# A change to a kernel

A Trainium2 kernel in raw Bass. Each change is traced through the code before it is run; then its result is given, and at the end why.

## The inputs

From the reference program:

~~~python
D_MODEL = 1024
BATCH = 1
SEQ = 512
DEPTH = 2
RW_HEADS = 8
RW_HEAD_DIM = 64
RW_WIDTH = RW_HEADS * RW_HEAD_DIM
RW_DECAY_RANK = 64
RW_ICLR_RANK = 64
RW_GATE_RANK = 128
RW_COLS = 3 * RW_WIDTH + RW_DECAY_RANK + RW_ICLR_RANK + RW_GATE_RANK
RW_GN_EPS = 64e-5
RET_HEADS = 4
RET_QK_DIM = 64
RET_V_DIM = 128
RET_QK_WIDTH = RET_HEADS * RET_QK_DIM
RET_V_WIDTH = RET_HEADS * RET_V_DIM
RET_COLS = 2 * RET_QK_WIDTH + 2 * RET_V_WIDTH
RET_CHUNK = 128
ROPE_BASE = 10000.0
SG_GROUPS = 4
SG_CHUNK = 128
SG_WIDTH = 512
SG_GROUP_DIM = SG_WIDTH // SG_GROUPS
SG_COLS = 2 * SG_WIDTH
N_BRANCH = 3
BRANCH_WIDTH = 512
GATE_COLS = N_BRANCH * D_MODEL
IN_COLS = RW_COLS + RET_COLS + SG_COLS + GATE_COLS
D_FF = 2816
CONV_WIDTH = 3
EPS = 1e-6
N_HEADS = 4
HEAD_DIM = 64
BR_WIDTH = N_HEADS * HEAD_DIM
N_BRANCH_2 = 5
N_MEM = 256
ROPE_THETA = 10000.0
Q_BLOCK = 128
DSA_TOPK_MAX = 256
IDX_HEADS = 4
IDX_DIM = 32
KV_LATENT = 128
NSA_KV_DIM = 64
CMP_LEN = 32
CMP_STRIDE = 16
def setup_inputs(seed=0):
    out = dict(first_inputs(seed))
    for name, value in second_inputs(seed + 1).items():
        if name != "x":
            out[name + "_2"] = value
    return out
def setup_inputs(seed=0):
    import zlib
    import numpy as np
    out = dict(_drawn_inputs(seed))
    spreads = {}
    factors = {'rw_w_up': 8.0,
     'rw_a0': 4.8,
     'rw_k_k': 4.971,
     'rw_k_a': 4.233,
     'rw_lnx_g': 4.426,
     'rw_lnx_b': 8.0,
     'sg_ln_g': 5.07,
     'sg_ln_b': 8.0,
     'ffn_conv_b': 3.88,
     'norm_g_2': 3.821,
     'kv_norm_2': 8.0,
     'nsa_pe_k_2': 8.0,
     'nsa_pe_v_2': 3.962,
     'nsa_wc1_k_2': 2.726,
     'nsa_wc2_k_2': 2.73,
     'mem_norm_2': 8.0,
     'final_norm_2': 2.788}
    for name, (base, spread) in spreads.items():
        noise = np.random.default_rng([zlib.crc32(name.encode()), seed]).standard_normal(out[name].shape)
        drawn = base * np.exp(spread * noise) if base else spread * noise
        out[name] = jnp.asarray(drawn.astype(out[name].dtype))
    for name, factor in factors.items():
        out[name] = (out[name] * factor).astype(out[name].dtype)
    return out
~~~

## The kernel

This version passes the check below. Parts that the changes do not touch are left out, as marked.

~~~python
from contextlib import ExitStack, contextmanager
import numpy as np
import concourse.bass as bass
import concourse.mybir as mybir
F32 = mybir.dt.float32
F32R = mybir.dt.float32r
I32 = mybir.dt.int32
ALU = mybir.AluOpType
ACT = mybir.ActivationFunctionType
AX = mybir.AxisListType
P = 128
T = 512
# ... lines 13 to 16 left out
NCH = T // CH
# ... lines 18 to 28 left out
    at, out = 0, {}
# ... lines 30 to 93 left out
class Own:
    def __init__(self, engine, sem):
        self.engine, self.sem, self.n = engine, sem, 0
# ... lines 97 to 101 left out
    def tell(self, sem):
        self.settle()
        self.engine.sem_inc(sem, 1)
# ... lines 105 to 112 left out
    sems = {name: stack.enter_context(nc.semaphore(f"{name}_{side}")) for name in names if not (landed and name in LANDED)}
# ... lines 114 to 122 left out
def slot(core, s, width):
    return core.slots[:, s * width:(s + 1) * width]
def load_ahead(sp, sems, core, split, unit, blocks, landed):
    sp.wait_ge(sems["split"], split)
    for n in range(RING):
        sp.dma_start(slot(core, n, blocks * P), unit(n)).then_inc(landed[n], 16)
def stream(sp, sems, core, unit, count, blocks=KD, ring=RING, freed="split", ahead=False):
# ... lines 130 to 142 left out
def high_part(act, sems, core, s, half):
    width = s[1]
    act.copy(core.wh[:, half, 0:width], slot(core, s[0], s[1])[:, 0:width]).then_inc(sems["rounded"], 1)
def low_part(dve, sems, core, s, half):
    width = s[1]
    dve.tensor_tensor(core.wl[:, half, 0:width], slot(core, s[0], s[1])[:, 0:width],
                      core.wh[:, half, 0:width].bitcast(F32), ALU.subtract).then_inc(sems["split"], 1)
# ... lines 150 to 156 left out
def first_high(act, sems, core, raw, tile=0):
    act.copy(core.wh[:, tile, 0:FIRST * P], raw[:, 0:FIRST * P]).then_inc(sems["first_rounded"], 1)
def other_high(act, sems, core, raw, tile=0):
    act.copy(core.wh[:, tile, FIRST * P:KD * P], raw[:, FIRST * P:KD * P]).then_inc(sems["rounded"], 1)
def first_low(dve, sems, core, raw, tile=0):
    dve.wait_ge(sems["first_rounded"], 1)
    at = slice(0, FIRST * P)
    dve.tensor_tensor(core.wl[:, tile, at], raw[:, at], core.wh[:, tile, at].bitcast(F32), ALU.subtract).then_inc(sems["first_split"], 1)
def other_low(dve, sems, core, raw, tile=0):
    dve.wait_ge(sems["rounded"], tile + 1)
    at = slice(FIRST * P, KD * P)
    dve.tensor_tensor(core.wl[:, tile, at], raw[:, at], core.wh[:, tile, at].bitcast(F32), ALU.subtract).then_inc(sems["split"], 1)
def await_first(pe, sems, k, tile=0):
# ... lines 170 to 172 left out
        pe.wait_ge(sems["split"], tile + 1)
# ... lines 174 to 184 left out
        .then_inc(sems["split"], 1)
# ... lines 186 to 195 left out
        pe.wait_ge(sems["split"], n + 1)
# ... lines 197 to 199 left out
def three_passes(pe, bank, core, half, h_ready=None, firsts=None, first=0):
# ... lines 201 to 205 left out
        mm = block_passes(pe, bank, core, half, k, core.hh[:, k, :], core.hl[:, k, :], k == 0, k == KD - 1)
# ... lines 207 to 211 left out
def project(pe, sems, core, count, h_ready=None, first=0):
    def tile(s, split, evacuated, h_ready=None):
        if h_ready is None:
            pe.wait_ge(sems["split"], split)
# ... lines 216 to 259 left out
def spread_root(pe, sems, core, first=0, bank=7):
    for c in range(NCH):
        mm = pe.matmul(core.banks[bank][:, c * CH:(c + 1) * CH], core.by_token[:, first + c:first + c + 1].to_broadcast([P, P]),
                       core.eye[:, :], start=True, stop=True)
    mm.then_inc(sems["spread"], 1)
OPENING = ["spread", "root_ready", "u_rounded", "u_split", *FIRSTS]
def opening_round(act, sems, core, gain, high, first=0):
# ... lines 267 to 286 left out
def start_loads(sp, sems, core, start, unit):
    def x(n):
        sp.dma_start(core.x[:, 2 * n:2 * n + 2, :], start.x[:, 2 * n:2 * n + 2, :]).then_inc(sems[f"x{n}"], 16)
    def weights(n):
        sp.dma_start(slot(core, n, KD * P), unit(n)).then_inc(sems[LANDED[n]], 16)
# ... lines 292 to 347 left out
def opening_split(dve, sems, core, gain, high, low, first=0):
    if first:
        dve.sem_inc(sems["split"], 1)
# ... lines 351 to 362 left out
def norm_scale(dve, sems, own, x, root, gain, out, tiles=KD):
# ... lines 364 to 407 left out
def rwkv(nc, core, layer, b, units, loads, y, landed, first_gates, first, start=None):
    par, small, con, banks = core.par, core.small, core.con, core.banks
# ... lines 410 to 457 left out
        at = CONST1[name] + l * RCH
# ... lines 459 to 468 left out
    with phase(nc, *LANDED, "projected", "evacuated", "scaled", "mixed", "rounded", "split", *NORM, *OPENING, "params", "x_spilled",
# ... lines 470 to 472 left out
               "own", "own_act", *(START if start is not None else ()), landed=landed) as (block, sems):
        @block.sync
        def _(sp):
# ... lines 476 to 493 left out
                sp.wait_ge(sems["split"], s - RING + 1)
                load(s)
                spill(s - 6)
            sp.wait_ge(sems["split"], count - 2)
# ... lines 498 to 508 left out
        def _(pe):
# ... lines 510 to 517 left out
                    pe.wait_ge(sems["split"], s + 1)
# ... lines 519 to 544 left out
            def lora_product(j):
                lo, m = 64 * (j % 2), j // 2
# ... lines 547 to 652 left out
                        pe.wait_ge(sems["y_out"], 2 * c)
# ... lines 654 to 716 left out
                    pe.wait_ge(sems["y_out"], 4 * (g - 1))
# ... lines 718 to 747 left out
        def _(act):
# ... lines 749 to 768 left out
            def product(j):
                m = j // 2 if j < 8 else j % 4
                act.wait_ge(sems["prep_mm"], j + 1)
                bank = banks[2 + j % 6][:, :]
# ... lines 773 to 828 left out
                steps(("tail", n))
# ... lines 830 to 860 left out
        def _(pool):
# ... lines 862 to 869 left out
        def _(dve):
            own = Own(dve, sems["own"])
# ... lines 872 to 884 left out
            for s in range(RW_TILES):
                bank = tile_bank(s)[:, :]
# ... lines 887 to 990 left out
                dve.tensor_copy(y[:, 0:2, t], banks[6][:, 0:P].rearrange("p (i n) -> p i n", i=2)).then_inc(sems["y_out"], 1)
                dve.tensor_copy(y[:, 2:4, t], second_kind(banks[6])).then_inc(sems["y_half"], 1)
                dve.wait_ge(sems["y_half"], c + 1)
                dve.tensor_tensor(y[:, 2:4, t], y[:, 2:4, t], second_kind(banks[7]), ALU.add).then_inc(sems["y_out"], 1)
# ... lines 995 to 1038 left out
            dve.wait_ge(sems["y_out"], 2 * NRC)
# ... lines 1040 to 1049 left out
class Extra:
    def __init__(self, unit, first, count, slots, banks, staging, early=(), first_slot=0, kept=None):
        self.unit, self.first, self.count, self.banks, self.staging = unit, first, count, banks, staging
# ... lines 1053 to 1055 left out
    def bank(self, t):
# ... lines 1057 to 1078 left out
def extra_transfers(sp, sems, core, e, begun=False, spilled=0, before_last=None):
# ... lines 1080 to 1085 left out
        sp.wait_ge(sems["split"], t - RING + 1)
# ... lines 1087 to 1095 left out
def extra_products(pe, sems, core, e, name):
    for n in range(e.pe_at, min(e.pe_at + e.blocks[name], KD * e.count)):
        t, k = divmod(n, KD)
        if k == 0:
            pe.wait_ge(sems["split"], t + 1)
            if t >= len(e.banks):
                pe.wait_ge(sems["evacuated"], t - len(e.banks) + 1)
        mm = block_passes(pe, e.bank(t)[:, :], core, t % 2, k, core.hh[:, k, :], core.hl[:, k, :], k == 0, k == KD - 1)
        if k == KD - 1:
            mm.then_inc(sems["projected"], 1)
    e.pe_at += e.blocks[name]
def extra_high(act, sems, core, e, t):
    if t < e.count:
        if t < e.skip:
            act.wait_ge(e.early[t][1], e.early[t][2])
        else:
            act.wait_ge(sems[LANDED[(t - e.skip) % RING]], 16 * (1 + (t - e.skip) // RING))
        if t >= 2:
            act.wait_ge(sems["projected"], t - 1)
        act.copy(core.wh[:, t % 2, 0:KD * P], e.raw(core, t)).then_inc(sems["rounded"], 1)
def extra_evacuations(act, sems, core, e, name):
    while e.act_at < e.done.get(name, 0):
        t = e.act_at
        act.wait_ge(sems["projected"], t + 1)
        if t >= 2 and not e.keeps(t):
            act.wait_ge(sems[SPILLED[t % 2]], 16 * (t // 2))
        act.copy(e.stage(t), e.bank(t)[:, :]).then_inc(sems["evacuated"], 1)
        e.act_at += 1
def extra_highs(act, sems, core, e, name):
    while e.high_at < e.done.get(name, 0):
        extra_high(act, sems, core, e, e.high_at + 2)
        e.high_at += 1
# ... lines 1128 to 1131 left out
            .then_inc(sems["split"], 1)
def extra_lows(dve, sems, core, e, name):
    while e.dve_at < e.done.get(name, 0):
        extra_low(dve, sems, core, e, e.dve_at + 2)
        e.dve_at += 1
def branches(nc, core, b, y_rw, y, y_sg, e, first_gates):
    con, banks, ident, par, small = core.con_b, core.banks, core.ident, core.par, core.small_b
# ... lines 1139 to 1150 left out
    with phase(nc, *EXTRA, "tables", "qk_landed", "v_landed", "sv_landed", "su_landed", "g_landed", "small_landed", "mean_mm",
# ... lines 1152 to 1156 left out
        def _(sp):
# ... lines 1158 to 1181 left out
        def _(pe):
# ... lines 1183 to 1224 left out
            for c in range(NCH):
# ... lines 1226 to 1228 left out
                if c < NCH - 1:
                    for h in range(4):
                        m, lo = h // 2, 64 * (h % 2)
# ... lines 1232 to 1235 left out
                    pe.wait_ge(sems["y_out"], 2 * c)
                for half in range(2):
                    for m in range(2):
                        h, lo = 2 * m + half, 64 * half
# ... lines 1240 to 1275 left out
        def _(act):
# ... lines 1277 to 1316 left out
                    act.copy(y[:, half::2, c * CH:(c + 1) * CH], wide(banks[(1, 7)[half]][:, 0:256], 2)).then_inc(sems["y_out"], 1)
# ... lines 1318 to 1351 left out
        def _(dve):
            own = Own(dve, sems["own"])
            scale = 64 ** -0.5
# ... lines 1355 to 1376 left out
                dve.wait_ge(sems["y_out"], 2 * (c + 1))
# ... lines 1378 to 1400 left out
                    dve.tensor_tensor(wide(b["scores"][:, c, :], 4)[:, h::2, :], wide(banks[2 + 2 * (c % 2) + h][:, 0:256], 2),
                                      wide(table("ret_decay", 512), 4)[:, h::2, :], ALU.mult).then_inc(sems["score_out"], 1)
# ... lines 1403 to 1405 left out
                    extra_lows(dve, sems, core, e, ("scores", 1))
# ... lines 1407 to 1420 left out
            bias = small[:, SMALL1B["sg_b"]:SMALL1B["sg_b"] + 512].rearrange("p (n o i) -> p n o i", n=4, o=1).to_broadcast([P, 4, NCH, P])
# ... lines 1422 to 1448 left out
                    extra_lows(dve, sems, core, e, (("scores", 3), ("y", 1))[c])
# ... lines 1450 to 1468 left out
def merge(nc, core, layer, gates, branch, out_units, ys, highs, lows, blocks, merged, gate, part, following, stored, reload, loads=(), ahead=None, last_stored=None):
    n_br = len(ys)
    kept = stored.shape[2]
    own = n_br - kept
    per = own + 1
    count = KD * per
    banks, x = core.banks, core.x
# ... lines 1476 to 1479 left out
    with nc.sbuf_tensor(f"squares{core.count}", [P, 3, T], F32) as core.squares, \
# ... lines 1481 to 1484 left out
        def width(n):
# ... lines 1486 to 1492 left out
        def _(sp):
# ... lines 1494 to 1511 left out
                sp.wait_ge(sems["split"], n - RING + 1)
# ... lines 1513 to 1523 left out
        def _(pe):
# ... lines 1525 to 1527 left out
                    pe.wait_ge(sems["split"], n + 1)
# ... lines 1529 to 1547 left out
                pe.wait_ge(sems["split"], n + 1)
# ... lines 1549 to 1563 left out
        def _(act):
# ... lines 1565 to 1614 left out
        def _(dve):
# ... lines 1616 to 1619 left out
                                      ALU.subtract).then_inc(sems["split"], 1)
# ... lines 1621 to 1679 left out
def ffn(nc, core, up_units, down_units, conv, high, low, landed, following, loads, rope=None, final=None, ahead=None):
    par, banks, x = core.par, core.banks, core.x
# ... lines 1682 to 1685 left out
    with nc.sbuf_tensor(f"squares{core.count}", [P, 3, T], F32) as core.squares, \
# ... lines 1687 to 1689 left out
        def width(n):
# ... lines 1691 to 1697 left out
        def _(sp):
# ... lines 1699 to 1701 left out
                sp.wait_ge(sems["split"], min(n - RING + 2, count) if n < count + RING else n - RING + 1)
# ... lines 1703 to 1717 left out
        def _(pe):
# ... lines 1719 to 1722 left out
                pe.wait_ge(sems["split"], n + 1)
# ... lines 1724 to 1742 left out
        def _(act):
# ... lines 1744 to 1790 left out
        def _(dve):
            own = Own(dve, sems["own"])
# ... lines 1793 to 1796 left out
                                      ALU.subtract).then_inc(sems["split"], 1)
# ... lines 1798 to 1805 left out
            for n in range(count):
                bank, c = banks[n % 4], conv[:, n % 4, :]
# ... lines 1808 to 1848 left out
def final_norm(nc, core, gain, out):
    with phase(nc, "normed", "stored", "spread") as (block, sems):
        @block.sync
        def _(sp):
# ... lines 1853 to 1857 left out
        def _(dve):
# ... lines 1859 to 1863 left out
        def _(pe):
# ... lines 1865 to 1873 left out
def split_weights(nc, core, blocks=KD, like=None):
    core.count = core.count + 1
# ... lines 1876 to 1878 left out
        core.wh = stack.enter_context(nc.sbuf_tensor(f"weights_high{core.count}", [P, 2, blocks * P], F32R))
        core.wl = stack.enter_context(nc.sbuf_tensor(f"weights_low{core.count}", [P, 2, blocks * P], F32R))
        yield
def block1_layer(nc, core, layer, w, positions, start=None):
    with ExitStack() as outer:
        def buf(stack, name, shape, dt=F32):
            return stack.enter_context(nc.sbuf_tensor(f"{name}{layer}", [P] + shape, dt))
        h_at = next_address(nc)
        core.hh, core.hl = buf(outer, "h_high1", [KD, T], F32R), buf(outer, "h_low1", [KD, T], F32R)
# ... lines 1888 to 1890 left out
        core.con = buf(outer, "con1_sb", [NCONST1])
# ... lines 1892 to 1927 left out
        merged, part = y_rs, y_rw[:, 2:4, :]
        def units(name, count):
            return lambda n: w[name][layer * count + n]
        one, other = core.landed[0:2]
        with split_weights(nc, core, 12), nc.sbuf_tensor(f"y_high1{layer}", [P, 12, T], F32R) as y_high, \
                nc.sbuf_tensor(f"y_low1{layer}", [P, 12, T], F32R) as y_low, nc.sbuf_tensor(f"gate1{layer}", [P, 4, T], F32) as gate, \
                nc.sbuf_tensor(f"stored1{layer}", [P, 2, 1, T], F32) as stored:
# ... lines 1935 to 1940 left out
    with nc.sbuf_tensor(f"h_high2{layer}", [P, KD, T], F32R) as core.hh, nc.sbuf_tensor(f"h_low2{layer}", [P, KD, T], F32R) as core.hl, \
            nc.sbuf_tensor(f"ffn_high{layer}", [P, FFN_TILES, T], F32R) as f_high, nc.sbuf_tensor(f"ffn_low{layer}", [P, FFN_TILES, T], F32R) as f_low, \
            nc.sbuf_tensor(f"conv{layer}", [P, 4, T], F32) as conv, split_weights(nc, core, DOWN):
# ... lines 1944 to 1953 left out
def by_tiles(w, rows):
    L, _, n = w.shape
# ... lines 1956 to 2009 left out
SCALE = 64 ** -0.5
# ... lines 2011 to 2020 left out
    at = np.arange(896)[None, :] - 384
# ... lines 2022 to 2037 left out
        self.whole, self.angle, self.turns = (placed(name, [4, T], dt, 4 * n)[:, :, :] for n, (name, dt) in
                                              enumerate((("whole_turns", I32), ("angles", F32), ("turns", F32))))
# ... lines 2040 to 2113 left out
def final_inverse(dve, sems, core, own):
# ... lines 2115 to 2120 left out
    own.tell(sems["scaled_f"])
# ... lines 2122 to 2133 left out
def project2(nc, core, units, b, p, gain, tmp, u_high, u_low, loads, landed, first_gates, first, last_gain=None):
    con, small, par, banks, tables = b["con"], core.small, core.par, core.banks, b["tables"]
    tl, count = TILES2, IN2_TILES
# ... lines 2137 to 2163 left out
    with phase(nc, *LANDED, "projected", "evacuated", "scaled", "rounded", "split", *NORM, *OPENING, "params", "x_normed", "x_spilled",
# ... lines 2165 to 2177 left out
        def _(sp):
            def spill():
                sp.dma_start(core.x_spill, core.x[:, :, :]).then_inc(sems["x_spilled"], 16)
            def swap(r):
                x, half, _, rows = turning[r]
# ... lines 2183 to 2197 left out
            for n in range(RING, count):
                sp.wait_ge(sems["split"], n - RING + 1)
                sp.dma_start(slot(core, n % RING, KD * P), units(n)).then_inc(sems[LANDED[n % RING]], 16)
                if n == 8:
                    sp.wait_ge(sems["sc_mm"], 1)
                    sp.dma_start(tile("idx_k")[32:64, :], tile("idx_k")[0:32, :]).then_inc(sems["index_copied"], 16)
# ... lines 2204 to 2240 left out
        def _(pe):
# ... lines 2242 to 2246 left out
            def values(name, done):
                for i in range(4):
                    for m in range(2):
                        mm = pe.transpose(banks[6 + i // 2][:, (i % 2) * 256 + m * P:(i % 2) * 256 + (m + 1) * P],
                                          p[:, tl[name] + m, i * P:(i + 1) * P], core.eye[:, :])
                mm.then_inc(sems[done], 1)
            def compressed(j):
                for half in range(2):
                    lo, row = 64 * half, 32 * (j % 4)
# ... lines 2256 to 2259 left out
            def beside(n):
                if n == 2:
                    await_tile(pe, "idx_k")
# ... lines 2263 to 2267 left out
                if n == 8:
# ... lines 2269 to 2271 left out
                    pe.matmul(banks[6][:, :], core.ones[:, :], tmp[:, 2, :], start=True, stop=True).then_inc(sems["ckv_sum"], 1)
                if n in INDEX_AT:
                    i, turn_n = INDEX_AT[n], INDEX_ORDER.index(INDEX_AT[n])
                    if turn_n == 0:
                        pe.wait_ge(sems["turned"], TURNED.index("idx_k") + 1)
# ... lines 2277 to 2280 left out
                    for h in range(4):
                        pe.matmul(banks[rel_banks[h]][:, 0:(i + 1) * P], tile("idx_q")[32 * h:32 * h + 32, i * P:(i + 1) * P],
                                  tile("idx_k")[32 * h:32 * h + 32, 0:(i + 1) * P], start=True, stop=True).then_inc(sems["rel_mm"], 1)
# ... lines 2284 to 2356 left out
            for n in range(count):
# ... lines 2358 to 2361 left out
                if n > first:
                    pe.wait_ge(sems["split"], n + 1)
# ... lines 2364 to 2378 left out
        def _(act):
            own = Own(act, sems["own_act"])
            def beside(n):
# ... lines 2382 to 2393 left out
                if n == 10:
# ... lines 2395 to 2400 left out
                    own.tell(sems["f_exped"])
# ... lines 2402 to 2411 left out
                if n == 17:
# ... lines 2413 to 2417 left out
                    act.mul(turned_f, banks[4][0:NH, :], -1.0 / SCALE).then_inc(sems["f_scaled"], 1)
                if n == 19:
# ... lines 2420 to 2422 left out
                    own.tell(sems["va_out"])
                for at, mm, turned, done in ((21, "fv_mm", "tm_fv", "fv_out"), (23, "sv_mm", "tm_sv", "sv_out")):
                    if n == at:
# ... lines 2426 to 2428 left out
                        own.tell(sems[done])
# ... lines 2430 to 2481 left out
        def _(dve):
# ... lines 2483 to 2515 left out
            def beside(n):
                if n == 4:
# ... lines 2518 to 2520 left out
                    own.tell(sems["f_biased"])
                if n in TURN_AT:
                    r = TURN_AT.index(n)
                    x, _, at, rows = turning[r]
# ... lines 2525 to 2532 left out
                    own.tell(sems["turned"])
                if n == 10:
# ... lines 2535 to 2539 left out
                    own.tell(sems["ckv_normed"])
                if n == 12:
# ... lines 2542 to 2544 left out
                    own.tell(sems["f_logged"])
                if n == 17:
# ... lines 2547 to 2550 left out
                    own.tell(sems["f_summed"])
# ... lines 2552 to 2575 left out
                if n == 26:
# ... lines 2577 to 2585 left out
                    own.tell(sems["placed"])
# ... lines 2587 to 2608 left out
def attention(nc, core, b, pairs, forgotten, e, first_gates):
# ... lines 2610 to 2622 left out
    def width(s):
# ... lines 2624 to 2628 left out
    with phase(nc, *EXTRA, "forgotten", "logit_mm", "masked", "exped", "inverted", "ready", "scaled", "t_mm", "t_out", "pv_mm",
               "y_out", "own", landed=core.landed[1]) as (block, sems):
        @block.sync
        def _(sp):
# ... lines 2633 to 2640 left out
        def _(pe):
            def logits(s):
                if not has(s):
                    return
                part, i = pair(s), steps[s][1]
                if s >= 2:
                    pe.wait_ge(sems["masked"], s - 1)
                w = width(s)
                for h in range(2):
                    mm = pe.matmul(banks[2 * (s % 2) + h][:, 0:w], part["q"][half(h), i * P:(i + 1) * P], part["k"][half(h), 0:w],
                                   start=True, stop=True)
                mm.then_inc(sems["logit_mm"], 1)
# ... lines 2653 to 2663 left out
            def values(s):
                if not has(s):
                    return
                part, i = pair(s), steps[s][1]
                pe.wait_ge(sems["t_out"], 2 * s + 2)
                done = sum(f < s for f in finished)
                if part["first"] and done:
                    pe.wait_ge(sems["y_out"], done)
                last = blocks(s)[-1]
                for rows, at in blocks(s):
                    for h in range(2):
                        mm = pe.matmul(banks[6][half(h), i * P:(i + 1) * P], part["values"](h, at // P), turned[0:rows, s % 2, h, at:at + P],
                                       start=(part["first"] and at == 0), stop=(part["last"] and (rows, at) == last))
                mm.then_inc(sems["pv_mm"], 1)
            for d in around:
                transposes(2 * d)
                extra_products(pe, sems, core, e, ("between", d))
                transposes(2 * d + 1)
                extra_products(pe, sems, core, e, ("turned", d))
# ... lines 2683 to 2686 left out
                extra_products(pe, sems, core, e, ("last", d))
        @block.scalar
        def _(act):
# ... lines 2690 to 2697 left out
            def evacuate(s):
                if not has(s):
                    return
                if s >= 2:
                    act.wait_ge(sems["pv_mm"], s - 1)
# ... lines 2703 to 2707 left out
            def scale(s):
# ... lines 2709 to 2712 left out
                act.mul(l, l, stats[:, s % 4, 5:6]).then_inc(sems["scaled"], 1)
            extra_high(act, sems, core, e, 0)
            extra_high(act, sems, core, e, 1)
            for d in around:
                extra_evacuations(act, sems, core, e, ("last", d - 1))
# ... lines 2718 to 2721 left out
                extra_highs(act, sems, core, e, ("last", d - 1))
                scale(2 * d + 2)
                scale(2 * d + 3)
            extra_evacuations(act, sems, core, e, ("last", around[-1]))
        @block.vector
        def _(dve):
            own = Own(dve, sems["own"])
            def mask(s):
# ... lines 2730 to 2736 left out
                w = width(s)
# ... lines 2738 to 2743 left out
                for h in range(2):
                    own(dve.tensor_tensor_reduce(out=probs[s % 4][:, h, 0:w], in0=banks[2 * (s % 2) + h][:, 0:w],
                                                 in1=pair(s)["mask"](h, steps[s][1]), scale=1.0, scalar=NEG * 1e-5, op0=ALU.add,
                                                 op1=ALU.max, accum_out=stats[:, s % 4, h:h + 1]))
                own.settle()
                dve.tensor_scalar(stats[:, s % 4, 2:4], stats[:, s % 4, 0:2], -SCALE, None, ALU.mult).then_inc(sems["masked"], 1)
            def normalise(s):
# ... lines 2751 to 2753 left out
                sums = stats[:, s % 4, 4:6]
                own(dve.tensor_scalar(sums, sums, 1e-30, None, ALU.max))
                own.settle()
                own(dve.reciprocal(sums, sums))
                own.settle()
                if pair(s)["row"] is not None:
                    own(dve.tensor_tensor(sums, sums, pair(s)["row"](steps[s][1]), ALU.mult))
                own.tell(sems["inverted"])
                l = probs[s % 4][:, 0, 0:width(s)]
                dve.tensor_scalar(l, l, stats[:, s % 4, 4:5], None, ALU.mult).then_inc(sems["ready"], 1)
            def output(s):
                if has(s) and s in finished:
                    dve.wait_ge(sems["pv_mm"], s + 1)
                    dve.tensor_tensor(pair(s)["out"], banks[6][:, :], pair(s)["z"], ALU.mult).then_inc(sems["y_out"], 1)
            extra_low(dve, sems, core, e, 0)
            for d in around:
                output(2 * d - 1)
# ... lines 2771 to 2773 left out
                    extra_low(dve, sems, core, e, 1)
                normalise(2 * d + 2)
                normalise(2 * d + 3)
                extra_lows(dve, sems, core, e, ("last", d - 1))
            dve.wait_ge(sems["y_out"], len(finished))
def stick_breaking(nc, core, b, p, e, following):
    con, banks = b["con"], core.banks
# ... lines 2781 to 2794 stand in the diff
            def load_following(t):
                sp.dma_start(following.raw(core, t), following.unit(following.first + t)).then_inc(core.landed[1][t], 16)
            def others():
                for t in range(1, RING):
                    sp.wait_ge(sems["split"], e.skip + t)
                    load_following(t)
            for t in range(e.skip, e.count):
                extra_load(sp, sems, core, e, t)
            load_following(0)
# ... lines 2804 to 2919 stand in the diff
    for d in range(-2, steps // 2 + 1):
        n = BESIDE_LATER[d - 12] if 12 <= d < steps // 2 else 0
        between, turned, last = (0, 0, 4) if d < 0 else (2, 3, 3) if d < 12 else (n // 2, n - n // 2, 0)
        slots += [(("between", d), between), (("turned", d), turned), (("last", d), last)]
    return slots
class TwoBuffers:
    def __init__(self, queries, others):
        self.queries, self.others = queries, others
    def __getitem__(self, at):
        rows, tiles, tokens = at
        if isinstance(tiles, slice):
# ... lines 2931 to 2934 left out
def block2_layer(nc, core, layer, w, con, tables):
    with ExitStack() as outer:
        def buf(stack, name, shape, dt=F32, rows=P):
            return stack.enter_context(nc.sbuf_tensor(f"{name}{layer}", [rows] + shape, dt))
        tl = TILES2
# ... lines 2940 to 2944 left out
        extra_high = nc.alloc_sbuf_tensor_at(f"extra_high{layer}", [P, 2, KD * P], F32R,
# ... lines 2946 to 2951 left out
        b["tm_fv"], b["tm_sv"] = (p[:, tl[n]:tl[n] + 2, :].rearrange("p a (c n) -> p (a c) n", c=2) for n in ("fox_v", "sb_v"))
        b["tm_kv"], b["tm_s"] = wide(p[:, tl["vs_vw"], :], 4), buf(inner, "tm_s", [4, N_SCALARS])
# ... lines 2954 to 2959 left out
        def stored_gate(t):
            return gates(t // N_STORED * N_BR2 + N_BR2 - N_STORED + t % N_STORED)
        with split_weights(nc, core, like=h_at), nc.sbuf_tensor(f"norm_tmp3{layer}", [P, 4, T], F32) as tmp:
# ... lines 2963 to 2969 left out
                return scored[:, start:start + (i + 1) * P]
            b["score"] = score
            project2(nc, core, lambda n: w["in2"][layer * IN2_TILES + n], b, p,
                     core.par[:, PAR2["norm"]:PAR2["norm"] + KD] if layer else core.both_gains[:, :], tmp, u_high, u_low,
                     loads, core.landed[0], stored_gate, 1 if layer else 0, None if layer else core.gains[:, 0:KD])
        x_flat = core.x[:, :, :].rearrange("p a t -> p (a t)")
        beside_stick = 5
# ... lines 2977 to 2996 stand in the diff
                b["probs"] = [buf(scratch, f"probs{n}", [2, T]) for n in range(4)]
                b["probsT"] = core.ring[:, 6 * T:10 * T].rearrange("p (a h t) -> p a h t", a=2, h=2)
                def causal(i):
                    at = CONST2["causal"] + 384 - i * P
                    return con[:, at:at + (i + 1) * P]
                def grow(i):
                    return (i + 1) * P
                def pair(name, m, k, values, mask, keys=grow, diagonal=None, row=None, first=True, last=True):
                    return {"q": p[:, tl[name + "_q"] + m, :], "k": k, "values": values, "mask": mask, "keys": keys,
                            "diagonal": diagonal, "row": row, "first": first, "last": last,
                            "out": p[:, tl[name + "_q"] + m, :], "z": p[:, tl[name + "_z"] + m, :]}
                forgotten = [p[:, tl[n], :] for n in ("ckv", "idx_q")] + [b["cum"][:, n, :] for n in range(2)]
                pairs = []
                for m in range(2):
# ... lines 3011 to 3015 left out
                    pairs.append(pair("nsa", m, p[:, tl["ks"], :], lambda h, j: b["tm_kv"][:, j, 0:64], lambda h, i: causal(i),
                                      row=gate(1), first=False, last=False))
                    pairs.append(pair("nsa", m, p[:, tl["kw"], :], lambda h, j: b["tm_kv"][:, j, 64:128], lambda h, i: causal(i),
                                      row=gate(2), first=False))
                def head(values, m):
                    return lambda h, j: values[:, j, (2 * m + h) * 64:(2 * m + h + 1) * 64]
                for m in range(2):
                    pairs.append(pair("fox", m, p[:, tl["fox_k"] + m, :], head(b["tm_fv"], m),
# ... lines 3024 to 3031 left out
                core.slots = core.ring
# ... lines 3033 to 3038 left out
        with split_weights(nc, core, 2 * N_BR2), nc.sbuf_tensor(f"y_high2{layer}", [P, 10, T], F32R) as y_high, \
                nc.sbuf_tensor(f"y_low2{layer}", [P, 10, T], F32R) as y_low, nc.sbuf_tensor(f"part2{layer}", [P, 2, T], F32) as part, \
                nc.sbuf_tensor(f"stored2{layer}", [P, 2, N_STORED, T], F32) as stored:
            ys, highs, lows = ([a[:, 2 * n:2 * n + 2, :] for n in range(N_BR2)] for a in (queries, y_high, y_low))
            merge(nc, core, layer, gates, lambda d: w["branch2"][layer * KD + d], lambda d: w["out2"][layer * KD + d], ys, highs, lows, 2,
                  merged, gate, part, following, stored, ((core.x[:, :, :], core.x_spill),), loads, None if following is None else
# ... lines 3045 to 3079 left out
def program(nc, w, positions, out):
# ... lines 3081 to 3087 left out
    with ExitStack() as stack:
        def buf(ctx, name, shape):
            return ctx.enter_context(nc.sbuf_tensor(name, [P] + shape, F32))
# ... lines 3091 to 3093 left out
        core.landed = [[stack.enter_context(nc.semaphore(f"{side}_{name}")) for name in LANDED] for side in ("one", "other", "third")]
# ... lines 3095 to 3141 left out
~~~

## The check

Each version is built for the chip and then run in the instruction-level simulator with its race detector on. The run must end, and the outputs must be finite and agree with the reference within bounds. A version can fail by a data race, a semaphore race, a deadlock, NaN or inf, wrong values, a read of memory that it has not written, or a refusal by the build. The simulator fills memory that was never written with NaN and refuses most reads of bytes that still belong to an earlier tile.

## Change 1, to the kernel above

~~~diff
--- before.py
+++ after.py
@@ -2781,14 +2781,18 @@
     tl = TILES2
     width = [T - j * P for j in range(4)]
     at = [sum(width[:j]) for j in range(5)]
-    zs, soft = b["z"], b["soft"]
     suffix, strict01, strict_neg = (con[:, CONST2[n]:CONST2[n] + P] for n in ("suffix", "strict01", "strict_neg"))
-    def span(buf, h, j):
-        return buf[:, h % 2, at[j]:at[j + 1]]
     cum, tails = [(4, 0), (5, 0), (6, 0), (6, 256)], b["tails"]
-    def z_bank(j):
-        at = 384 if j == 3 else 0
-        return banks[(0, 1, 2, 1)[j]][:, at:at + width[j]]
+    def zs(h):
+        return b["z"][h]
+    def soft(h):
+        return b["soft"][h % 3]
+    def part(buf, j):
+        return buf[:, at[j]:at[j + 1]]
+    def z_bank(h, j):
+        start = 384 if j == 3 else 0
+        return banks[((0, 2, 0, 2), (1, 7, 1, 7))[h % 2][j]][:, start:start + width[j]]
+    made = {(h, j): n + 1 for n, (j, h) in enumerate([(j, h) for j in (0, 1, 3, 2) for h in range(2)])}
     with phase(nc, *EXTRA, "z_mm", "z_out", "logged", "soft", "tails", "cum_mm", "less", "weights", "pv_mm", "y_out", "own", "own_act") as (block, sems):
         @block.sync
         def _(sp):
@@ -2804,116 +2808,156 @@
             extra_transfers(sp, sems, core, e, begun=True, before_last=others)
         @block.tensor
         def _(pe):
-            def logits(h):
-                m, lo = h // 2, 64 * (h % 2)
-                q, k = p[lo:lo + 64, tl["sb_q"] + m, :], p[lo:lo + 64, tl["sb_k"] + m, :]
-                for j in range(4):
-                    if h and j == 0:
-                        pe.wait_ge(sems["z_out"], 4 * h)
-                    if j == 3:
-                        extra_products(pe, sems, core, e, ("first", h - 1))
-                        pe.wait_ge(sems["z_out"], 4 * h + 2)
-                    pe.matmul(z_bank(j), k[:, j * P:(j + 1) * P], q[:, j * P:], start=True, stop=True)\
-                        .then_inc(sems["z_mm"], 1)
-            logits(0)
-            extra_products(pe, sems, core, e, "lead")
-            for h in range(4):
-                m, lo = h // 2, 64 * (h % 2)
-                if h < 3:
-                    logits(h + 1)
+            def logits(m, js):
+                for j in js:
+                    for h in (2 * m, 2 * m + 1):
+                        lo = 64 * (h % 2)
+                        q, k = p[lo:lo + 64, tl["sb_q"] + m, :], p[lo:lo + 64, tl["sb_k"] + m, :]
+                        pe.matmul(z_bank(h, j), k[:, j * P:(j + 1) * P], q[:, j * P:], start=True, stop=True)\
+                            .then_inc(sems["z_mm"], 1)
+            def sums(h):
                 pe.wait_ge(sems["soft"], h + 1)
                 if h:
                     pe.wait_ge(sems["less"], h)
                 for j in range(4):
                     bank, c = cum[j]
-                    pe.matmul(banks[bank][:, c:c + width[j]], suffix, span(soft, h, j), start=True, stop=(j == 3))
+                    pe.matmul(banks[bank][:, c:c + width[j]], suffix, part(soft(h), j), start=True, stop=(j == 3))
                     if j == 2:
-                        pe.matmul(banks[bank][:, c + P:c + 2 * P], core.ones[:, :], span(soft, h, 3), start=False, stop=True)
+                        pe.matmul(banks[bank][:, c + P:c + 2 * P], core.ones[:, :], part(soft(h), 3), start=False, stop=True)
                 pe.wait_ge(sems["tails"], h + 1)
                 for j in (1, 0):
                     bank, c = cum[j]
-                    tail = (tails[:, P:3 * P], tails[:, 0:P])[j]
-                    pe.matmul(banks[bank][:, c + P:c + 2 * P], core.ones[:, :], span(soft, h, j + 1)[:, 0:P], start=False, stop=False)
+                    tail = (tails[h % 2][:, P:3 * P], tails[h % 2][:, 0:P])[j]
+                    pe.matmul(banks[bank][:, c + P:c + 2 * P], core.ones[:, :], part(soft(h), j + 1)[:, 0:P], start=False, stop=False)
                     mm = pe.matmul(banks[bank][:, c + 2 * P:c + width[j]], core.ones[:, :], tail, start=False, stop=True)
                 mm.then_inc(sems["cum_mm"], 1)
-                extra_products(pe, sems, core, e, h)
-                if h:
-                    pe.wait_ge(sems["y_out"], h)
-                pe.wait_ge(sems["weights"], h + 1)
+            def values(m):
+                pe.wait_ge(sems["weights"], 2 * m + 2)
                 for j in range(4):
-                    mm = pe.matmul(banks[7][lo:lo + 64, j * P:], b["tm_sv"][:, j, h * 64:(h + 1) * 64],
-                                   span(zs, h, j), start=(j == 0), stop=(j == 3))
+                    for h in (2 * m, 2 * m + 1):
+                        lo = 64 * (h % 2)
+                        mm = pe.matmul(banks[7][lo:lo + 64, j * P:], b["tm_sv"][:, j, h * 64:(h + 1) * 64],
+                                       part(zs(h), j), start=(j == 0), stop=(j == 3))
                 mm.then_inc(sems["pv_mm"], 1)
+            logits(0, (0, 1, 3))
+            extra_products(pe, sems, core, e, "lead")
+            pe.wait_ge(sems["z_out"], 4)
+            logits(0, (2,))
+            extra_products(pe, sems, core, e, "gap")
+            pe.wait_ge(sems["z_out"], 8)
+            logits(1, (0, 1, 3))
+            sums(0)
+            extra_products(pe, sems, core, e, "sums0")
+            pe.wait_ge(sems["z_out"], 12)
+            logits(1, (2,))
+            sums(1)
+            extra_products(pe, sems, core, e, "sums1")
+            pe.wait_ge(sems["z_out"], 14)
+            values(0)
+            extra_products(pe, sems, core, e, "values")
+            sums(2)
+            extra_products(pe, sems, core, e, "sums2")
+            sums(3)
+            extra_products(pe, sems, core, e, "sums3")
+            pe.wait_ge(sems["y_out"], 1)
+            values(1)
         @block.scalar
         def _(act):
             own = Own(act, sems["own_act"])
-            def whole(buf, h):
-                return buf[:, h % 2, 0:at[4]]
+            def scores(h, js):
+                for j in js:
+                    act.wait_ge(sems["z_mm"], 8 * (h // 2) + made[h % 2, j])
+                    own(act.mul(part(zs(h), j), z_bank(h, j), SCALE))
+                    own(act.activation(part(soft(h), j), z_bank(h, j), ACT.Abs, scale=SCALE))
+                    own.tell(sems["z_out"])
             def logarithm(h):
-                if h >= 2:
-                    act.wait_ge(sems["pv_mm"], h - 1)
-                for j in range(4):
-                    act.wait_ge(sems["z_mm"], 4 * h + j + 1)
-                    own(act.mul(span(zs, h, j), z_bank(j), SCALE))
-                    own(act.activation(span(soft, h, j), z_bank(j), ACT.Abs, scale=SCALE))
-                    own.tell(sems["z_out"])
-                if h == 0:
-                    extra_high(act, sems, core, e, 1)
-                own(act.activation(whole(soft, h), whole(soft, h), ACT.Exp, scale=-1.0))
+                own(act.activation(soft(h)[:, :], soft(h)[:, :], ACT.Exp, scale=-1.0))
                 own.settle()
-                act.activation(whole(soft, h), whole(soft, h), ACT.Ln, bias=core.ones[:, 0:1]).then_inc(sems["logged"], 1)
+                act.activation(soft(h)[:, :], soft(h)[:, :], ACT.Ln, bias=core.ones[:, 0:1]).then_inc(sems["logged"], 1)
+            def weights(h):
+                act.wait_ge(sems["less"], h + 1)
+                act.activation(zs(h)[:, :], zs(h)[:, :], ACT.Exp).then_inc(sems["weights"], 1)
             extra_high(act, sems, core, e, 0)
             act.preload_act_table_set(LOG_AND_EXP)
+            scores(0, (0, 1, 3))
+            extra_high(act, sems, core, e, 1)
+            act.wait_ge(sems["split"], 1)
+            scores(1, (0, 1, 3))
+            extra_evacuations(act, sems, core, e, "lead")
+            scores(0, (2,))
             logarithm(0)
-            for h in range(4):
-                extra_evacuations(act, sems, core, e, h - 1 if h else "lead")
-                if h < 3:
-                    logarithm(h + 1)
-                extra_highs(act, sems, core, e, h - 1 if h else "lead")
-                act.wait_ge(sems["less"], h + 1)
-                act.activation(whole(zs, h), whole(zs, h), ACT.Exp).then_inc(sems["weights"], 1)
-            extra_evacuations(act, sems, core, e, 3)
+            scores(1, (2,))
+            logarithm(1)
+            extra_highs(act, sems, core, e, "lead")
+            extra_evacuations(act, sems, core, e, "gap")
+            act.wait_ge(sems["split"], 2)
+            scores(2, (0, 1, 3))
+            act.wait_ge(sems["cum_mm"], 1)
+            scores(3, (0, 1, 3))
+            extra_highs(act, sems, core, e, "gap")
+            weights(0)
+            scores(2, (2,))
+            logarithm(2)
+            scores(3, (2,))
+            weights(1)
+            extra_evacuations(act, sems, core, e, "sums1")
+            logarithm(3)
+            extra_highs(act, sems, core, e, "sums1")
+            weights(2)
+            extra_evacuations(act, sems, core, e, "sums2")
+            weights(3)
+            extra_evacuations(act, sems, core, e, "sums3")
         @block.vector
         def _(dve):
             own = Own(dve, sems["own"])
             def softplus(h):
                 dve.wait_ge(sems["logged"], h + 1)
-                a = slice(0, at[4])
-                own(dve.scalar_tensor_tensor(out=soft[:, h % 2, a], in0=zs[:, h % 2, a], scalar=0.0, in1=soft[:, h % 2, a],
+                own(dve.scalar_tensor_tensor(out=soft(h)[:, :], in0=zs(h)[:, :], scalar=0.0, in1=soft(h)[:, :],
                                              op0=ALU.max, op1=ALU.add))
                 own.settle()
                 for j in range(4):
-                    d = span(soft, h, j)[:, 0:P]
+                    d = part(soft(h), j)[:, 0:P]
                     own(dve.tensor_tensor(d, d, strict01, ALU.mult))
                 own.tell(sems["soft"])
-                two, three = span(soft, h, 2), span(soft, h, 3)
-                own(dve.tensor_tensor(tails[:, 0:P], two[:, P:2 * P], three, ALU.add))
-                own(dve.tensor_tensor(tails[:, P:2 * P], span(soft, h, 1)[:, P:2 * P], two[:, 0:P], ALU.add))
+                if h >= 2:
+                    dve.wait_ge(sems["cum_mm"], h - 1)
+                tail, one, two, three = tails[h % 2], *(part(soft(h), j) for j in (1, 2, 3))
+                own(dve.tensor_tensor(tail[:, 0:P], two[:, P:2 * P], three, ALU.add))
+                own(dve.tensor_tensor(tail[:, P:2 * P], one[:, P:2 * P], two[:, 0:P], ALU.add))
                 own.settle()
-                own(dve.tensor_tensor(tails[:, 2 * P:3 * P], span(soft, h, 1)[:, 2 * P:3 * P], tails[:, 0:P], ALU.add))
+                own(dve.tensor_tensor(tail[:, 2 * P:3 * P], one[:, 2 * P:3 * P], tail[:, 0:P], ALU.add))
                 own.tell(sems["tails"])
                 for j in range(4):
-                    d = span(zs, h, j)[:, 0:P]
+                    d = part(zs(h), j)[:, 0:P]
                     own(dve.tensor_tensor(d, d, strict_neg, ALU.add))
                 own.settle()
+            def less(h):
+                dve.wait_ge(sems["cum_mm"], h + 1)
+                for j in range(4):
+                    bank, c = cum[j]
+                    own(dve.scalar_tensor_tensor(out=part(zs(h), j), in0=banks[bank][:, c:c + width[j]], scalar=-1.0,
+                                                 in1=part(zs(h), j), op0=ALU.mult, op1=ALU.add))
+                own.tell(sems["less"])
+            def output(m):
+                dve.wait_ge(sems["pv_mm"], m + 1)
+                dve.tensor_tensor(p[:, tl["sb_q"] + m, :], banks[7][:, :], p[:, tl["sb_z"] + m, :], ALU.mult)\
+                    .then_inc(sems["y_out"], 1)
             extra_low(dve, sems, core, e, 0)
             extra_low(dve, sems, core, e, 1)
             softplus(0)
-            for h in range(4):
-                dve.wait_ge(sems["cum_mm"], h + 1)
-                for j in range(4):
-                    bank, c = cum[j]
-                    own(dve.scalar_tensor_tensor(out=span(zs, h, j), in0=banks[bank][:, c:c + width[j]], scalar=-1.0,
-                                                 in1=span(zs, h, j), op0=ALU.mult, op1=ALU.add))
-                own.tell(sems["less"])
-                if h < 3:
-                    softplus(h + 1)
-                extra_lows(dve, sems, core, e, h - 1 if h else "lead")
-                dve.wait_ge(sems["pv_mm"], h + 1)
-                m, lo = h // 2, 64 * (h % 2)
-                dve.tensor_tensor(p[lo:lo + 64, tl["sb_q"] + m, :], banks[7][lo:lo + 64, :], p[lo:lo + 64, tl["sb_z"] + m, :],
-                                  ALU.mult).then_inc(sems["y_out"], 1)
-            dve.wait_ge(sems["y_out"], 4)
+            softplus(1)
+            extra_lows(dve, sems, core, e, "lead")
+            less(0)
+            extra_lows(dve, sems, core, e, "gap")
+            less(1)
+            softplus(2)
+            softplus(3)
+            output(0)
+            extra_lows(dve, sems, core, e, "sums1")
+            less(2)
+            less(3)
+            output(1)
+            dve.wait_ge(sems["y_out"], 2)
 BESIDE_LATER = (2, 6, 4, 4, 4, 4, 4, 4, 6, 2, 6, 2)
 def beside_attention(steps):
     slots = []
@@ -2977,20 +3021,21 @@
         with ExitStack() as stack:
             b["cum"], b["stats"] = buf(stack, "cum", [2, T]), buf(stack, "stats", [4, 6])
             with ExitStack() as scratch:
-                b["z"] = core.ring[:, 0:2560].rearrange("p (h n) -> p h n", h=2)
-                b["soft"] = core.ring[:, 2560:5120].rearrange("p (h n) -> p h n", h=2)
+                columns = 10 * P
+                b["soft"] = [core.ring[:, (2 + n) * columns:(3 + n) * columns] for n in range(3)]
                 core.slots = x_flat
                 core.wh = extra_high
                 with ExitStack() as own:
-                    b["tails"] = buf(own, "tails", [3 * P])
+                    b["tails"] = [buf(own, "tails", [3 * P])[:, :], p[:, tl["idx_k"], 0:3 * P]]
                     aligned(nc, own, f"stick_pad{layer}", h_at)
                     core.wl = buf(own, "stick_low", [2, KD * P], F32R)
+                    b["z"] = [core.ring[:, n * columns:(n + 1) * columns] for n in range(2)]
+                    b["z"] += [buf(own, f"more_z{n}_", [columns])[:, :] for n in range(2)]
                     attention_gates = Extra(
                         stored_gate, beside_stick, KD * N_STORED - beside_stick, beside_attention(4 * PAIRS2),
                         core.banks[7:8], [core.ring[:, 5 * T - P:6 * T - P], p[:, tl["kc_vc"], :]], first_slot=RING - 1)
                     stick_breaking(nc, core, b, p, Extra(
-                        stored_gate, 0, beside_stick, [(("first", -1), 2), ("lead", 6), *((slot, n) for h in range(4) for slot, n in (
-                            (("first", h), 2 if h < 3 else 0), (h, 6 if h < 3 else 8)))],
+                        stored_gate, 0, beside_stick, [("lead", 8), ("gap", 8), ("sums0", 4), ("sums1", 4), ("values", 4), ("sums2", 4), ("sums3", 8)],
                         core.banks[3:4], [p[:, tl[n], :] for n in ("ckv", "kc_vc")],
                         [(early_stick(core, t), core.early_stick[t], 16 * (layer + 1)) for t in range(2)]), attention_gates)
                 core.wl = extra_low
~~~

### Trace

1. Hunks in order.
 - Hunk 1: `zs` and `soft` become functions of the head. `z_bank(h, j)` uses banks 0 and 2 for even heads, 1 and 7 for odd ones. `made` numbers the score matmuls.
 - Hunk 2, PE: the per-head loop becomes `logits(m, js)`, `sums(h)` and `values(m)`. The waits on `z_out` become 4, 8, 12 and 14.
 - Hunk 2, ACT: `scores`, `logarithm` and `weights`, with new waits on `split` and `cum_mm`.
 - Hunk 2, DVE: `softplus`, `less` and `output(m)`. `y_out` now ends at 2.
 - Hunk 3: three `soft` and two `z` buffers in `core.ring`, two new `more_z` buffers, a second `tails` in `idx_k`, and a new slot list for the extra products.

2. `made` and the matmul count. The enumeration gives (0,j0)=1, (1,j0)=2, (0,j1)=3, (1,j1)=4, (0,j3)=5, (1,j3)=6, (0,j2)=7, (1,j2)=8. `logits(0, (0, 1, 3))` increments `z_mm` six times in exactly that order, and `logits(0, (2,))` adds two. The second pair adds 8, matching `8 * (h // 2)`. The data of each score block is therefore present before ACT reads it.

3. Bank reuse through `z_out`. ACT tells after each block: h0 j0, j1, j3 bring it to 3, and h1 j0 to 4. PE waits 4 before j2 rewrites banks 0 and 1, so both j0 reads are over. After h1 j1, j3 the value is 6, and the two j2 blocks bring it to 7 and 8; PE waits 8 before the second pair rewrites all four banks. Heads 2 and 3 then give 9 to 14: 12 covers j0 of both, and 14 frees bank 7 for `values(0)`. Each rewrite of the same columns is ordered.

4. Two blocks sharing a bank. For an even head, `z_bank` puts j1 at bank 2 columns 0:384 and j3 at bank 2 columns 384:512; for an odd head the same columns lie in bank 7. Does anything separate ACT reading j1 from PE writing j3?
 - PE issues h0 j1 (`z_mm`=3), h1 j1 (4), h0 j3 (5) and h1 j3 (6) with no wait between them.
 - ACT waits only `z_mm >= 3` before `act.mul(part(zs(h), j), z_bank(h, j), SCALE)` and the Abs on bank 2.
 - The tell for that block brings `z_out` to 2. PE's first wait on `z_out` is for 4, after the j3 matmuls and the "lead" products.

 So ACT's two reads of bank 2 and PE's j3 write of bank 2 are unordered, over the same 128 partitions. The columns are disjoint, but the Trainium skill's PSUM page says a TensorE write and a ScalarE read on one bank and quadrant collide whichever columns they touch, and that ordering must go by bank × quadrant.

5. Could that be ordered indirectly, or lie far apart in time? ACT waits for 1, then reads j0 twice (512 columns each) and settles, then needs 3. PE has one 384-column matmul, h1 j1, between increment 3 and the j3 write. ACT's j1 work is two passes of 384 columns, beginning at or after increment 3. The j3 write falls near or inside that work, and no semaphore keeps it out.

 The removed lines had exactly this order: `if j == 3:` followed by `pe.wait_ge(sems["z_out"], 4 * h + 2)`. At h=0 bank 1 held no older j3 block, so that wait could only keep PE out of the bank until ACT had finished j1. The new code has no counterpart. The same gap occurs in bank 7 for h1 and again in both banks for heads 2 and 3.

6. The two row halves. Heads 0 and 1 use K rows 0:64 and 64:128, which are different row tiles. Their matmuls go to banks 0/2 against 1/7, so the pair never meets in one bank. In `values`, both heads use bank 7 at output partitions 0:64 and 64:128, with K=128; each `start` clears only its own quadrants. This closes.

7. Extra products. The slots are lead 8 (tile 0), gap 8 (1), sums0+sums1 (2), values+sums2 (3), sums3 8 (4): 40 blocks for five tiles. Bank 3 is the only bank, so tile t waits `evacuated >= t`. The ACT evacuations stand after "lead", "gap", "sums1", "sums2" and "sums3", the names at which the tiles end. Tile 2 needs `split` 3, from `extra_lows("lead")` after `softplus(1)`; tile 3 needs 4, from "gap" after `less(0)`; tile 4 needs 5, from "sums1".

8. Does any engine wait on a cycle?
 - PE at `sums(0)` needs `soft` 1, which needs `logged` 1, reached on ACT after `z_mm` 7, already issued.
 - ACT at `scores(3)` needs `cum_mm` 1, from `sums(0)`, which precedes the `z_out` 12 wait.
 - PE at `values(0)` needs `weights` 2, hence `less` 2, hence `cum_mm` 2 from the earlier `sums(1)`.
 - `output(0)` needs `pv_mm` 1, from `values(0)`; DVE is then in order for `less(2)`.
 - `sums(3)` needs `less` 3, and `values(1)` needs `y_out` 1 and `weights` 4.

 Every wait is met by earlier work, so no cycle appears.

9. Reused buffers. `soft(3)` is `soft(0)`; `scores(3)` waits `cum_mm` 1, and PE reached that only after `tails` 1, so PE and DVE reads are done. `tails[h % 2]` at h=2 and 3 waits `cum_mm` 1 and 2. `sums(h)` waits `less` h before restarting banks 4 to 6. `weights(h)` exponentiates `zs(h)` after `less`, and `values` waits for both heads. All 1280 columns of `zs` and `soft` are written before the whole-buffer activations.

10. Placement. `soft(2)` takes ring columns 5120:6400. The ring's width and `early_stick` are left out, so the two `split` waits that guard the early weights cannot be checked against addresses. The two `more_z` buffers add 10 KiB per partition; the total cannot be formed. `idx_k` as a tail buffer is written before it is read; whether it is otherwise live rests on left-out lines.

11. `output(m)` reads bank 7 over 128 partitions and `sb_z` over the same partitions. It writes `sb_q + m` after all score matmuls of pair m, which precede `pv_mm` on PE. It is legal and ordered.

12. Weighing. The counts, the chain and the reuse of columns hold. The fault on the printed lines is step 4: PE's j3 score write and ACT's j1 read share bank 2 (then bank 7) with nothing between them, met in the first pair of heads. The remaining doubts are whether the check treats disjoint columns of one bank as a conflict, and the unseen ring width. The forecast is a PSUM bank conflict reported as a data race.

Verdict before the run: it fails with a data race (chance of passing: 36 in 100).

### Result

The version failed with a data race.

~~~text
PsumBankConflict: PSUM bank conflict (core 0): Activation READ(banks1) and the earlier PE WRITE(banks1) both use PSUM bank 2, partitions 0-31, and nothing orders them: the earlier instruction is PE instruction #11478 and engine Activation is only synchronized with PE instructions through #11476.
Prior Instruction I-18649 :  PE Matmult out=[dt.float32@banks1_set+384:[[1024, 128], [1, 128]]] in=[dt.float32@queries0_set+2432:[[6144, 64], [1, 128]], dt.float32@others0_set+384:[[11776, 64], [1, 128]]] start_tensor_calc=True stop_tensor_calc=True tile_size=(64, 128) tile_position=(0, 0)  update:S[z_mm_b]++1
Current Instruction I-18871 : ACT Activation wait:S[z_mm_b]>=3 out=[dt.float32@ring_set+512:[[6400, 128], [1, 384]]] in=[dt.float32@banks1_set:[[1024, 128], [1, 384]], 0, 0.125, 0] func=ActivationFunctionType.Identity  update:S[own_act_b]++1
~~~

## Trying a fix

Step 4 found this fault. `banks1_set+384` is head 0's j3 write, #11478; Activation's j1 read waits `z_mm_b` >= 3, reaching only #11476. Each j3 needs its head's j1 tell. Head 3's must follow `sums(0)`, since ACT first waits `cum_mm` 1.

~~~diff
--- before.py
+++ after.py
@@ -2814,4 +2814,6 @@
                         lo = 64 * (h % 2)
                         q, k = p[lo:lo + 64, tl["sb_q"] + m, :], p[lo:lo + 64, tl["sb_k"] + m, :]
+                        if j == 3:
+                            pe.wait_ge(sems["z_out"], 8 * m + 2 + 3 * (h % 2))
                         pe.matmul(z_bank(h, j), k[:, j * P:(j + 1) * P], q[:, j * P:], start=True, stop=True)\
                             .then_inc(sems["z_mm"], 1)
@@ -2846,9 +2848,8 @@
             extra_products(pe, sems, core, e, "gap")
             pe.wait_ge(sems["z_out"], 8)
-            logits(1, (0, 1, 3))
+            logits(1, (0, 1))
             sums(0)
             extra_products(pe, sems, core, e, "sums0")
-            pe.wait_ge(sems["z_out"], 12)
-            logits(1, (2,))
+            logits(1, (3, 2))
             sums(1)
             extra_products(pe, sems, core, e, "sums1")
~~~

The waits become 2, 5, 10 and 13, the j1 tells of heads 0 to 3, so every j3 write follows the reads of its bank. The `z_mm` order stays as `made` numbers it. Wait 13 covers the removed 12, which would now deadlock before head 2's j3. `sums(0)` needs nothing from the second pair, so no cycle appears. The early weights' addresses and the use of `idx_k` remain unseen and could hide a second fault; a pass is more likely than not. Chance of passing: 73 in 100.

The patched version passed the check.

The pass confirms that the order added before the j3 writes closes the conflict; the patched version was not run on a chip. It cures the fault and gives up issuing the second pair's j3 ahead of `sums(0)`. "Each j3 needs its head's j1 tell" is false for head 3: in the failing version ACT's `cum_mm` wait already put its j1 read after that write. Its j3 "must follow `sums(0)`" only because the patch adds the wait for 13. The patch therefore orders more than the fault asks: with the waits 2, 5 and 10 alone, all of `logits(1, (0, 1, 3))` could stay before `sums(0)` and the wait for 12 could stay where it was. That narrower version was not run.

## Why change 1 failed

The rule comes from the PSUM page of the Trainium skill: accesses by two engines to one bank and quadrant need an order, even at disjoint columns. Before the change, `4 * h + 2` held the j3 write until j1 had been read. On a chip an overlap would raise `PSUM_COLLISION` and can return wrong read data; whether the two overlap there was not measured.

The trace in hindsight. The forecast was right, and by the true cause, found in steps 4 and 5.

Step 5 is false in "again in both banks for heads 2 and 3". For head 2 the gap is real: ACT waits 11 and j3 is 13. For head 3 `act.wait_ge(sems["cum_mm"], 1)` precedes `scores(3, (0, 1, 3))`, and in the failing version `sums(0)` follows all of `logits(1, (0, 1, 3))` on PE, so bank 7 is ordered there.

The result settles the doubt in step 12: disjoint columns of one bank do conflict. The message's stride of 6400 also closes the ring width of step 10, where `soft` ends at 6400. Steps 7 and 10 rested partly on left-out lines (`e.done`, `early_stick`); the patched version's pass shows no second fault behind them that the check finds.

To carry over. When a change reorders matmuls, moves their outputs or drops a wait, list every pair of blocks that share a PSUM bank and a 32-partition quadrant, and check that any two accesses to them by different engines are ordered, in either direction and even at disjoint columns.
